# Mixer chunk scores: third level moved to masked copies on the Vector engine, and diagonal-tile assembly moved from the Scalar engine to GpSimd

A Trainium2 kernel in raw Bass, reviewed for correctness before it was run.

## The reference

~~~python
import jax, jax.numpy as jnp
from jax import lax
import numpy as np
D_MODEL = 1024
BATCH = 1
SEQ = 1024
DEPTH = 1
D_MIX = D_MODEL
D_CONV = D_MIX // 2
CONV_GROUPS = 8
CONV_WIDTH = 31
D_HGRN = D_MIX - D_CONV
HGRN_HEADS = 4
HGRN_HEAD_DIM = D_HGRN // HGRN_HEADS
HGRN_CHUNK = 64
D_IN = 2 * D_CONV + 4 * D_HGRN
PEER_HEADS = 8
PEER_KEY_DIM = 256
PEER_N_KEYS = 128
PEER_N_EXPERTS = PEER_N_KEYS * PEER_N_KEYS
PEER_TOPK = 16
PEER_BLOCK = 128
EPS = 1e-6
kernel_name = "hybrid_conv_hgrn2_peer_block"
def rmsnorm(x, g):
    xf = x.astype(jnp.float32)
    xf = xf * lax.rsqrt(jnp.mean(xf * xf, axis=-1, keepdims=True) + EPS)
    return (xf * g.astype(jnp.float32)).astype(x.dtype)
def conformer_conv(a, gate, conv_w, conv_b, norm_g, norm_b):
    bsz, s, _ = a.shape
    h = a * jax.nn.sigmoid(gate)
    h = lax.conv_general_dilated(
        h, conv_w[:, None, :].astype(h.dtype), window_strides=(1,),
        padding=[(CONV_WIDTH - 1, 0)],
        dimension_numbers=('NWC', 'WIO', 'NWC'),
        feature_group_count=D_CONV) + conv_b.astype(h.dtype)
    hf = h.astype(jnp.float32).reshape(bsz, s, CONV_GROUPS, D_CONV // CONV_GROUPS)
    mu = jnp.mean(hf, axis=-1, keepdims=True)
    var = jnp.mean(jnp.square(hf - mu), axis=-1, keepdims=True)
    hf = ((hf - mu) * lax.rsqrt(var + EPS)).reshape(bsz, s, D_CONV)
    hf = hf * norm_g.astype(jnp.float32) + norm_b.astype(jnp.float32)
    return jax.nn.silu(hf).astype(a.dtype)
def _hgrn2_chunk(state, inp):
    q, k, v, log_f = inp
    b = jnp.cumsum(log_f, axis=2)
    inter = jnp.einsum('bhtk,bhkv->bhtv', q * jnp.exp(b), state)
    tri = jnp.tril(jnp.ones((HGRN_CHUNK, HGRN_CHUNK), dtype=bool))
    diff = b[:, :, :, None, :] - b[:, :, None, :, :]
    decay = jnp.exp(jnp.where(tri[:, :, None], diff, -jnp.inf))
    scores = jnp.einsum('bhtk,bhsk,bhtsk->bhts', q, k, decay)
    intra = jnp.einsum('bhts,bhsv->bhtv', scores, v)
    b_last = b[:, :, -1, :]
    state = (jnp.exp(b_last)[..., None] * state
             + jnp.einsum('bhsk,bhsv->bhkv', k * jnp.exp(b_last[:, :, None, :] - b), v))
    return state, inter + intra
def hgrn2(q_in, f_in, i_in, g_in, lb, norm_g):
    bsz, s, _ = q_in.shape
    shp = (bsz, s, HGRN_HEADS, HGRN_HEAD_DIM)
    lbh = lb.reshape(HGRN_HEADS, HGRN_HEAD_DIM)
    z = f_in.astype(jnp.float32).reshape(shp)
    f = lbh + (1.0 - lbh) * jax.nn.sigmoid(z)
    log_f = jnp.log(f)
    k = (1.0 - lbh) * jax.nn.sigmoid(-z)
    q = jax.nn.silu(q_in.astype(jnp.float32)).reshape(shp)
    v = i_in.astype(jnp.float32).reshape(shp)
    nc = s // HGRN_CHUNK
    def to_chunks(t):
        return t.reshape(bsz, nc, HGRN_CHUNK, HGRN_HEADS, HGRN_HEAD_DIM).transpose(1, 0, 3, 2, 4)
    state0 = jnp.zeros((bsz, HGRN_HEADS, HGRN_HEAD_DIM, HGRN_HEAD_DIM), jnp.float32)
    _, o = lax.scan(_hgrn2_chunk, state0,
                    (to_chunks(q), to_chunks(k), to_chunks(v), to_chunks(log_f)))
    o = o.transpose(1, 0, 3, 2, 4).reshape(shp)
    o = o * lax.rsqrt(jnp.mean(o * o, axis=-1, keepdims=True) + EPS)
    o = o.reshape(bsz, s, D_HGRN) * norm_g.astype(jnp.float32)
    o = o * jax.nn.silu(g_in.astype(jnp.float32))
    return o.astype(q_in.dtype)
def peer(xn, w_query, sub_keys, u_tab, v_tab):
    bsz, s, d = xn.shape
    xt = xn.reshape(-1, d)
    t = xt.shape[0]
    q = (xt @ w_query).reshape(t, PEER_HEADS, 2, PEER_KEY_DIM // 2)
    sc = jnp.einsum('thpd,hpnd->thpn', q, sub_keys).astype(jnp.float32)
    s1, i1 = lax.top_k(sc[:, :, 0], PEER_TOPK)
    s2, i2 = lax.top_k(sc[:, :, 1], PEER_TOPK)
    cand = (s1[..., :, None] + s2[..., None, :]).reshape(t, PEER_HEADS, PEER_TOPK * PEER_TOPK)
    top_s, ci = lax.top_k(cand, PEER_TOPK)
    experts = (jnp.take_along_axis(i1, ci // PEER_TOPK, axis=-1) * PEER_N_KEYS
               + jnp.take_along_axis(i2, ci % PEER_TOPK, axis=-1))
    gate = jax.nn.softmax(top_s, axis=-1).astype(xn.dtype)
    nb = t // PEER_BLOCK
    def block(args):
        xb, eb, gb = args
        u = u_tab[eb]
        act = jax.nn.gelu(jnp.einsum('thkd,td->thk', u, xb), approximate=False)
        return jnp.einsum('thk,thkd->td', gb * act, v_tab[eb])
    y = lax.map(block, (xt.reshape(nb, PEER_BLOCK, d),
                        experts.reshape(nb, PEER_BLOCK, PEER_HEADS, PEER_TOPK),
                        gate.reshape(nb, PEER_BLOCK, PEER_HEADS, PEER_TOPK)))
    return y.reshape(bsz, s, d)
def setup_inputs(seed: int = 0) -> dict:
    key = jax.random.key(seed)
    ks = jax.random.split(key, 16)
    f32 = jnp.float32
    nrm = lambda k, shp, sc: jax.random.normal(k, shp, f32) * sc
    return {
        "x": jax.random.normal(ks[0], (BATCH, SEQ, D_MODEL), f32),
        "norm_mix_g": 1.0 + nrm(ks[1], (DEPTH, D_MODEL), 0.02),
        "w_in": nrm(ks[2], (DEPTH, D_MODEL, D_IN), D_MODEL ** -0.5),
        "conv_w": nrm(ks[3], (DEPTH, CONV_WIDTH, D_CONV), CONV_WIDTH ** -0.5),
        "conv_b": nrm(ks[4], (DEPTH, D_CONV), 0.02),
        "conv_norm_g": 1.0 + nrm(ks[5], (DEPTH, D_CONV), 0.02),
        "conv_norm_b": nrm(ks[6], (DEPTH, D_CONV), 0.02),
        "hgrn_lb_logits": nrm(ks[7], (DEPTH + 1, D_HGRN), 0.1),
        "hgrn_norm_g": 1.0 + nrm(ks[8], (DEPTH, D_HGRN), 0.02),
        "w_out": nrm(ks[9], (DEPTH, D_MIX, D_MODEL), D_MIX ** -0.5),
        "norm_ffn_g": 1.0 + nrm(ks[10], (DEPTH, D_MODEL), 0.02),
        "peer_w_query": nrm(ks[11], (DEPTH, D_MODEL, PEER_HEADS * PEER_KEY_DIM), D_MODEL ** -0.5),
        "peer_sub_keys": nrm(ks[12], (DEPTH, PEER_HEADS, 2, PEER_N_KEYS, PEER_KEY_DIM // 2),
                             (PEER_KEY_DIM // 2) ** -0.5),
        "peer_u": nrm(ks[13], (DEPTH, PEER_N_EXPERTS, D_MODEL), D_MODEL ** -0.5),
        "peer_v": nrm(ks[14], (DEPTH, PEER_N_EXPERTS, D_MODEL), 0.5),
        "final_norm_g": 1.0 + nrm(ks[15], (D_MODEL,), 0.02),
    }
def reference(x, norm_mix_g, w_in, conv_w, conv_b, conv_norm_g, conv_norm_b, hgrn_lb_logits,
              hgrn_norm_g, w_out, norm_ffn_g, peer_w_query, peer_sub_keys, peer_u, peer_v,
              final_norm_g):
    lb_all = jnp.cumsum(jax.nn.softmax(hgrn_lb_logits.astype(jnp.float32), axis=0), axis=0)
    splits = [D_CONV, 2 * D_CONV, 2 * D_CONV + D_HGRN, 2 * D_CONV + 2 * D_HGRN,
              2 * D_CONV + 3 * D_HGRN]
    h = x
    for l in range(DEPTH):
        xn = rmsnorm(h, norm_mix_g[l])
        proj = xn @ w_in[l]
        a, a_gate, qh, fh, ih, gh = jnp.split(proj, splits, axis=-1)
        y_conv = conformer_conv(a, a_gate, conv_w[l], conv_b[l], conv_norm_g[l], conv_norm_b[l])
        y_hgrn = hgrn2(qh, fh, ih, gh, lb_all[l], hgrn_norm_g[l])
        h = h + jnp.concatenate([y_conv, y_hgrn], axis=-1) @ w_out[l]
        h = h + peer(rmsnorm(h, norm_ffn_g[l]), peer_w_query[l], peer_sub_keys[l],
                     peer_u[l], peer_v[l])
    return rmsnorm(h, final_norm_g)
_drawn_inputs = setup_inputs
def setup_inputs(seed=0):
    import zlib
    import numpy as np
    out = dict(_drawn_inputs(seed))
    spreads = {}
    factors = {}
    for name, (base, spread) in spreads.items():
        noise = np.random.default_rng([zlib.crc32(name.encode()), seed]).standard_normal(out[name].shape)
        drawn = base * np.exp(spread * noise) if base else spread * noise
        out[name] = __import__('jax').numpy.asarray(drawn.astype(out[name].dtype))
    for name, factor in factors.items():
        out[name] = (out[name] * factor).astype(out[name].dtype)
    return out
~~~

## The kernel before

This version passed the check below.

Parts that the change does not touch are left out, as marked.

~~~python
from contextlib import ExitStack
import concourse.bass as bass
from concourse import mybir
from concourse.bass import IndirectOffsetOnAxis, ds
P = 128
T = 1024
D = 1024
TB = T // P
KC = D // P
HALF = 512
NH = T // HALF
CG = 4
TAPS = 31
PAD = TAPS - 1
GROUP = 64
CHUNK = 64
LEVELS = 6
HEADS = 8
HP = 2 * HEADS
NK = 128
TOPK = 16
SEL = HEADS * TOPK
GATHERED = 2
DENSE = TB - GATHERED
TD = DENSE * P
DHALF = TD // 2
GT = 32
CPG = 4
GROUPS = NK // CPG
PIECES = CPG
NSTAT = 16
EPS = 1e-6
BASE = 1
FOUR = 4
NEG = -3.0e38
XS = 16.0
WS = 256.0
BACK = 1.0 / (XS * WS)
ALU = mybir.AluOpType
ACT = mybir.ActivationFunctionType
# ... lines 41 to 45 left out
AX = mybir.AxisListType
PAR = {}
# ... lines 48 to 52 left out
NPAR = _at
EARLY_BANK = 4
# ... lines 55 to 57 left out
class Ring:
# ... lines 59 to 65 left out
    def high(self, act, s, turn):
        act.wait_ge(self.w_in[s], 16 * turn + 16)
        act.activation(self.wh[:, s, :], self.wf[:, s, :], ACT.Copy, scale=WS)
        act.activation(self.wf[:, s, :], self.wf[:, s, :], ACT.Copy, scale=WS).then_inc(self.w_hi, 1)
    def low(self, pool, s, item):
        pool.wait_ge(self.w_hi, item + (self.base + 1))
        pool.tensor_tensor(self.wl[:, s, :], self.wf[:, s, :], self.wh[:, s, :], ALU.subtract).then_inc(self.w_lo, 1)
    def first_load(self, sp, table):
        for s in range(2):
# ... lines 75 to 85 left out
EARLY_X = 2
# ... lines 87 to 89 left out
class NormSplit:
# ... lines 91 to 100 left out
    def out(self, t, u):
        return slice(4 * u, 4 * u + 4), slice(t * P, (t + 1) * P)
    def bank(self, t, u):
        return self.psum[:, self.banks[(2 * t + u) % 4], :]
    def square(self, act, t):
# ... lines 106 to 112 left out
    def high(self, act, t):
        for u in range(2):
            k, cols = self.out(t, u)
            act.wait_ge(self.tp_done, 2 * (self.first + t) + u + 1)
            act.activation(self.xh[:, k, cols], self.bank(t, u).rearrange("p (k n) -> p k n", k=4),
                           ACT.Copy).then_inc(self.hi_ok, 1)
    def mean(self, dve, t):
        dve.wait_ge(self.sq_done, self.first + t + 1)
# ... lines 121 to 146 left out
def hybrid_block(nc, x, const_f, const_b, const_m, const_e, params, mix_g, ffn_g, w_stream, w_v, w_out, w_q,
                 keys, u_t, u_rows, v_t, final_g, out, gates, acts, normed):
    top = ExitStack()
    with top:
        def sb(ctx, name, shape, dt):
            return ctx.enter_context(nc.sbuf_tensor(name, shape, dt))
        def sems(name):
            return top.enter_context(nc.semaphore(name))
        psum = top.enter_context(nc.psum_tensor("psum", [P, 8, HALF], F32))
# ... lines 156 to 209 left out
class Head:
# ... lines 211 to 234 left out
    def high_weight(self, act, c):
        act.wait_ge(self.w_ok, c + 1)
        act.activation(self.w_first[0][:, c, :], self.at[:, 0, c, :], ACT.Copy).then_inc(self.w_hi, 1)
    def low_weight(self, pool, c):
        pool.wait_ge(self.w_hi, c + 1)
        pool.tensor_tensor(self.w_first[1][:, c, :], self.at[:, 0, c, :], self.w_first[0][:, c, :],
                           ALU.subtract).then_inc(self.w_lo, 1)
    def load_gates(self, sp, g, par):
        sp.dma_start(self.gt[:, par, :, :, :].rearrange("p b c t -> p b (c t)"),
# ... lines 244 to 256 left out
def mixer(nc, ctx, sb, sems, norms, psum, x, x_in, gain_in, spare, small, region_x, y, region_k, region_w, ident, group_mean, stat, const_b, const_m,
# ... lines 258 to 287 left out
    pad_ok = sems("pad_ok")
    lb_step = sems("lb_step")
    lb_exp = sems("lb_exp")
    ln_ok = sems("ln_ok")
    key_ok = sems("key_ok")
    conv = sems("conv")
    GATES, AS, F, Q, G = (0, 2), (1, 3), (4, 6), (6, 8), (8, 10)
    STREAM = (0, 2, 1, 3)
    BEFORE_V, V_ITEMS = F[0], KC // 2
    V_FIRST = 2 * BEFORE_V
    V_TURNS = TB // 4
    def item(turn, s, before_v):
        return 2 * turn + s + (0 if before_v else V_ITEMS)
    in_glu = glu[:, :, :].rearrange("p c n -> p (c n)")[:, 0:8 * CG * P].rearrange(
        "p (i h t) -> p i h t", i=8, h=CG)
    hg_rest = hg_flat[:, :].rearrange("p (i h t) -> p i h t", i=6, h=CG)
    lev = [in_glu[:, i] for i in range(LEVELS)]
    k_end, q_beg = in_glu[:, LEVELS], in_glu[:, LEVELS + 1]
    near_k, near_q = (hg_rest[:, i] for i in range(2))
    att, k_end_t = (hg_rest[:, 2 + i] for i in range(2))
    state = [hg_rest[:, 4 + i] for i in range(2)]
    decay = sb(ctx, "hg_decay", [P, CG, 2], F32)
    LV = LEVELS + 1
    TINY, HUGE = 1e-34, 1e34
    SCORE = (0, 1, 6)
    NS = len(SCORE)
    G_BANK = 7
    G_FIRST, G_SECOND = 3, 5
    g_mm, g_out = sems("gate_mm"), sems("gate_out")
    def gate_half(n):
        c, h = divmod(n, NH)
        return G[0] + c // 2, c % 2, c, slice(h * HALF, (h + 1) * HALF)
    def unit(buf, n):
        c, h = divmod(n, NH)
        return buf[:, c, h * HALF:(h + 1) * HALF]
    C_BANK = SCORE[1]
    c_mm, c_ok = sems("center_mm"), sems("center_ok")
    init = sems("hg_init")
    x_sub, x_exp, q_mul = sems("x_sub"), sems("x_exp"), sems("q_mul")
    sc_mm, sc_ok = sems("sc_mm"), sems("sc_ok")
    kt_mm, kt_ok = sems("kt_mm"), sems("kt_ok")
    u_mm, s_ok, o_mm, o_ok = sems("u_mm"), sems("s_ok"), sems("o_mm"), sems("o_ok")
    BY_BLOCKS = 3
    CENTER_AT = 2
    TILE = 32
    LC = LV + 1
    near_att = sb(ctx, "hg_near", [P, CG, TILE], F32)
    near_m = sb(ctx, "hg_near_m", [P, LEVELS + 1, TILE], I32)
    LAST_QUERY = (1, 1)
    LAST_BANK = 3
    def bank(i):
        return psum[:, i, :].rearrange("p (h t) -> p h t", h=CG)
    def blocks(l):
        hs = CHUNK >> l
        for first in range(0, P, 2 * hs if l < BY_BLOCKS else TILE):
            if l < BY_BLOCKS:
                t = slice(first + hs, first + 2 * hs)
                yield slice(first, first + hs), t, t if l < 2 else slice(hs, 2 * hs)
            else:
                tile = slice(first, first + TILE)
                yield tile, tile, slice(0, TILE)
    def seg(ap, n):
        return ap.rearrange("p h (s i) -> p h s i", i=n)
    with nc.Block() as blk:
        @blk.sync
        def _(sp):
            def load(turn, s):
                ring.load(sp, s, w_stream[ds(turn * 2 + s, 1), :, :])
            ring.first_load(sp, w_stream)
            for i in range(EARLY_X, TB // 2):
                load_pair(sp, y, x, x_in, i)
            sp.dma_start(cm[:, :], const_m).then_inc(masks_in, 16)
            for turn in range(1, BEFORE_V):
                for s in range(2):
                    sp.wait_ge(w_lo, BASE + item(turn, s, True) - 1)
                    ring.load(sp, s, w_stream[2 * STREAM[turn] + s:2 * STREAM[turn] + s + 1, :, :])
            for j in range(V_ITEMS):
                sp.wait_ge(w_lo, BASE + V_FIRST + j - 1)
                sp.dma_start(wf[:, j % 2, :], w_v[j, :, :]).then_inc(w_in[j % 2], 16)
            with sp.Fori(BEFORE_V, Q[0] + 1) as turn:
                for s in range(2):
                    sp.wait_ge(w_lo, BASE + item(turn, s, False) - 1)
                    load(turn, s)
            def put(j):
                sp.wait_ge(wo_lo, j + 1)
                sp.dma_start(stash[j, :, 0:HALF], wo_h[:, j % 2, :].bitcast(F32)).then_inc(wo_out[j % 2], 16)
                sp.dma_start(stash[KC + j, :, 0:HALF], wo_l[:, j % 2, :].bitcast(F32)).then_inc(wo_out[j % 2], 16)
            for j in range(KC):
                if j >= 2:
                    put(j - 2)
                sp.dma_start(wo_raw[:, j % 2, :], w_out[j * P:(j + 1) * P, :]).then_inc(wo_in[j % 2], 16)
            put(KC - 2)
            put(KC - 1)
            with sp.Fori(Q[0] + 1, G[0] + 1) as turn:
                for s in range(2):
                    sp.wait_ge(w_lo, BASE + item(turn, s, False) - 1)
                    load(turn, s)
            for s in range(2):
                sp.wait_ge(w_lo, BASE + item(G[0], s, False) + 1)
                ring.load(sp, s, w_stream[2 * (G[0] + 1) + s:2 * (G[0] + 1) + s + 1, :, :])
            for i in range(2):
                sp.wait_ge(wo_out[i], 32 * (KC // 2))
        @blk.tensor
        def _(pe):
            begin(pe, proj)
            def first_turn(s, h, start, end):
                b, cols = 2 * s + h, slice(h * HALF, (h + 1) * HALF)
                if start == 0:
                    pe.wait_ge(w_lo, BASE + s + 1)
                    pe.wait_ge(norm.lo_ok, TB * (h + 1))
                    pe.wait_ge(proj_out[b], BASE)
# ... lines 399 to 405 left out
            def turns(first, end, before_v, skip=0):
                with pe.Fori(first, end) as turn:
                    for s in range(2):
                        pe.wait_ge(w_lo, BASE + item(turn, s, before_v) + 1)
                        for h in range(NH):
                            b = 2 * s + h
# ... lines 412 to 433 left out
            turns(BEFORE_V, F[1], False)
            pe.wait_ge(w_lo, BASE + V_FIRST + V_ITEMS)
            for t in range(TB):
                a, cols = psum[:, t % 4, :], slice(t * P, (t + 1) * P)
# ... lines 438 to 449 left out
            def gate_part(n, first, end):
                turn, s, _, cols = gate_half(n)
                if first == 0:
                    pe.wait_ge(w_lo, BASE + item(turn, s, False) + 1)
                    if n:
                        pe.wait_ge(g_out, n)
# ... lines 456 to 463 left out
            for n in range(TB):
                v_blk = val[:, n, :].rearrange("p (h t) -> p h t", h=CG)
                for l in range(LV):
                    keys, queries = (lev[l], lev[l]) if l < LEVELS else (near_k, near_q)
                    pe.wait_ge(q_mul, BASE + n * (LV + 2) + (l + 1))
                    pe.wait_ge(sc_ok, BASE + n * LC + max(l + 1 - NS, 0))
                    if n and SCORE[l % NS] == C_BANK:
                        pe.wait_ge(c_ok, n)
# ... lines 472 to 475 left out
                    last.then_inc(sc_mm, 1)
                pe.wait_ge(q_mul, BASE + n * (LV + 2) + (LV + 1))
                pe.wait_ge(kt_ok, BASE + n)
                for hh in range(CG):
# ... lines 480 to 490 left out
                last.then_inc(u_mm, 1)
                pe.wait_ge(sc_ok, BASE + n * LC + LV)
                pe.matmul(psum[:, C_BANK, :], group_mean, unit(y, n), start=True, stop=True).then_inc(c_mm, 1)
                gate_part(n, G_FIRST, G_SECOND)
                pe.wait_ge(sc_ok, BASE + n * LC + LC)
                pe.wait_ge(o_ok, BASE + n)
                for hh in range(CG):
                    pe.matmul(bank(5)[:, hh, :], v_blk[:, hh, :], att[:, hh, :], start=(hh == 0), stop=False,
                              skip_group_check=True)
                pe.wait_ge(q_mul, BASE + n * (LV + 2) + (LV + 2))
                pe.wait_ge(s_ok, BASE + n)
                for hh in range(CG):
# ... lines 503 to 507 left out
        def _(act):
# ... lines 509 to 547 left out
            for j in range(V_ITEMS):
                act.wait_ge(w_in[j % 2], 16 * (BEFORE_V + j // 2) + 16)
                act.activation(wvh[:, 2 * j:2 * j + 2, :], wf[:, j % 2, :].rearrange("p (a n) -> p a n", a=2),
                               ACT.Copy, scale=WS)
                act.activation(wf[:, j % 2, :], wf[:, j % 2, :], ACT.Copy, scale=WS).then_inc(w_hi, 1)
            slices(AS[1], 0, None, 2, False)
            with act.Fori(*F) as turn:
                slices(turn, F[0], forget, 2, False)
            for t in range(TB):
                act.wait_ge(proj[t % 4], BASE + F[1] + t // 4 + 1)
                act.activation(val[:, t, :], psum[:, t % 4, :], ACT.Copy, scale=BACK).then_inc(proj_out[t % 4], 1)
                act.wait_ge(wo_in[t % 2], 16 * (t // 2) + 16)
                if t >= 2:
                    act.wait_ge(wo_out[t % 2], 32 * (t // 2))
                act.activation(wo_h[:, t % 2, :], wo_raw[:, t % 2, :], ACT.Copy, scale=WS)
                act.activation(wo_raw[:, t % 2, :], wo_raw[:, t % 2, :], ACT.Copy, scale=WS).then_inc(wo_hi, 1)
            act.wait_ge(lb_step, BASE + 7)
            for b in range(4):
# ... lines 566 to 571 left out
            def outputs(n):
                act.wait_ge(o_mm, BASE + n + 1)
                act.activation(y[:, 4:8, ds(n * P, P)], bank(5), ACT.Copy)
                act.activation(logf[:, :, ds(n * P, P)], bank(5), ACT.Square).then_inc(o_ok, 1)
            def centered(n):
                act.wait_ge(c_mm, n + 1)
                act.activation(unit(y, n), psum[:, C_BANK, :], ACT.Copy)
                act.activation(key[:, :, ds(n * P, P)], bank(C_BANK), ACT.Square).then_inc(c_ok, 1)
            def gates(n):
                _, _, c, cols = gate_half(n)
                act.wait_ge(g_mm, n + 1)
                act.activation(gte[:, c, cols], psum[:, G_BANK, :], ACT.Copy, scale=BACK).then_inc(g_out, 1)
            def levels(n):
                b_blk = logf[:, :, ds(n * P, P)]
                if n == 0:
                    act.wait_ge(conv, BASE + CG * TAPS + CG)
                for hh in range(CG):
                    last = act.activation(k_end[:, hh, :], b_blk[:, hh, :], ACT.Exp, scale=-1.0,
                                          bias=b_blk[:, hh, P - 1:P])
                last.then_inc(x_exp, 1)
                for l in range(LEVELS):
                    hs = CHUNK >> l
                    act.wait_ge(x_sub, BASE + n * LV + (l + 1))
                    a = seg(lev[l], 2 * hs)
                    act.activation(a[:, :, :, 0:hs], a[:, :, :, 0:hs], ACT.Exp, scale=-1.0)
                    act.activation(a[:, :, :, hs:2 * hs], a[:, :, :, hs:2 * hs], ACT.Exp).then_inc(x_exp, 1)
                    if n and l == CENTER_AT:
                        centered(n - 1)
                act.wait_ge(x_sub, BASE + n * LV + LV)
                act.activation(near_k, near_q, ACT.Exp, scale=-1.0)
                act.activation(near_q, near_q, ACT.Exp).then_inc(x_exp, 1)
            def last_queries():
                turn = Q[0] + 1
                for s in range(2):
                    for h in range(NH):
                        if (s, h) == LAST_QUERY:
                            levels(0)
                        b = 2 * s + h
                        act.wait_ge(proj[b], BASE + V_TURNS + turn + 1)
                        silu_to(qry)(psum[:, b, :], turn * 2 + (s - 2 * Q[0]), h).then_inc(proj_out[b], 1)
                    if s == 0:
                        high(turn + 1, s, False)
            def decays(n, first):
                b_blk = logf[:, :, ds(n * P, P)]
                if first:
                    last_queries()
                else:
                    levels(n)
                if not first:
                    outputs(n - 1)
                    gates(n - 1)
                act.wait_ge(o_mm, BASE + n)
                act.activation(q_beg, b_blk, ACT.Exp).then_inc(x_exp, 1)
                act.wait_ge(s_ok, BASE + n)
                act.activation(decay[:, :, 0:1], b_blk[:, :, P - 1:P], ACT.Exp).then_inc(x_exp, 1)
                for l in range(BY_BLOCKS):
                    act.wait_ge(sc_mm, BASE + n * LV + (l + 1))
                    for s, t, to in blocks(l):
                        out = att if l < 2 else near_att
                        last = act.activation(out[s, :, to], bank(SCORE[l % NS])[s, :, to], ACT.Copy)
                    last.then_inc(sc_ok, 1)
                if n == 0:
                    ring.high(act, 1, first_g)
                if n in (NH, 2 * NH):
                    ring.high(act, n // NH - 1, first_g + 1)
                act.wait_ge(kt_mm, BASE + n + 1)
                act.wait_ge(u_mm, BASE + n)
                act.activation(k_end_t, bank(2), ACT.Copy).then_inc(kt_ok, 1)
                act.wait_ge(sc_ok, BASE + n * LC + LV)
                for first in range(0, P, TILE):
                    tile = slice(first, first + TILE)
                    last = act.activation(att[tile, :, tile], near_att[tile, :, :], ACT.Copy)
                last.then_inc(sc_ok, 1)
            first_g = (V_ITEMS + 2 * G[0]) // 2
            for n in range(TB):
                decays(n, n == 0)
            centered(TB - 1)
            outputs(TB - 1)
            gates(TB - 1)
        @blk.gpsimd
        def _(pool):
            begin(pool, [ring.w_lo, pad_ok, key_ok])
            def low(turn, s, before_v):
                ring.low(pool, s, item(turn, s, before_v))
            pool.memset(glu[:, :, 0:PAD], 0.0).then_inc(pad_ok, 1)
            pool.dma_start(restart[:, :], const_b[:, P * 8:P * 8 + T]).then_inc(restart_in, 16)
            for s in range(2):
                ring.low(pool, s, s)
            pool.wait_ge(restart_in, 16)
            pool.memset(restart[:, :].rearrange("p (b i) -> p b i", i=P)[:, :, CHUNK:CHUNK + 1],
                        1.0).then_inc(pad_ok, 1)
            with pool.Fori(1, BEFORE_V) as turn:
                for s in range(2):
                    low(turn, s, True)
            for j in range(V_ITEMS):
                pool.wait_ge(w_hi, BASE + V_FIRST + j + 1)
                pool.tensor_tensor(wvl[:, 2 * j:2 * j + 2, :], wf[:, j % 2, :].rearrange("p (a n) -> p a n", a=2),
                                   wvh[:, 2 * j:2 * j + 2, :], ALU.subtract).then_inc(w_lo, 1)
            with pool.Fori(BEFORE_V, F[1] + 1) as turn:
                for s in range(2):
                    low(turn, s, False)
            for j in range(KC):
                pool.wait_ge(wo_hi, j + 1)
                pool.tensor_tensor(wo_l[:, j % 2, :], wo_raw[:, j % 2, :], wo_h[:, j % 2, :],
                                   ALU.subtract).then_inc(wo_lo, 1)
            pool.wait_ge(lb_step, BASE + 7)
            for b in range(4):
                pool.wait_ge(proj_out[b], BASE + F[1])
            for c in range(CG):
                pool.tensor_scalar(key[:, c, :], key[:, c, :], omlb[:, c:c + 1], 1.0,
                                   ALU.mult, ALU.mult).then_inc(key_ok, 1)
            with pool.Fori(F[1] + 1, G[0]) as turn:
                for s in range(2):
                    low(turn, s, False)
            for i in range(2):
                pool.wait_ge(wo_out[i], 32 * (KC // 2))
            pool.memset(att, 0.0)
            pool.memset(near_att[:, :, :], 0.0)
            pool.memset(state[0], 0.0).then_inc(init, 1)
            ring.low(pool, 0, item(G[0], 0, False))
            for n in range(TB):
                if n == 0:
                    ring.low(pool, 1, item(G[0], 1, False))
                if n in (NH, 2 * NH):
                    s = n // NH - 1
                    ring.low(pool, s, item(G[0] + 1, s, False))
            pool.tensor_scalar(hgrn_gain, param("hgrn_g"), XS, None, ALU.mult)
        @blk.vector
        def _(dve):
            begin(dve, [lb_step, conv])
            dve.tensor_tensor(group_mean, ident, group_mean, ALU.subtract)
            l0, l1 = param("lb0"), param("lb1")
            dve.tensor_tensor(tmp[0], l0, l1, ALU.max).then_inc(lb_step, 1)
            dve.wait_ge(lb_step, BASE + 1)
            dve.tensor_tensor(tmp[1], l0, tmp[0], ALU.subtract).then_inc(lb_step, 1)
            dve.tensor_tensor(tmp[4], l1, tmp[0], ALU.subtract).then_inc(lb_step, 1)
            dve.wait_ge(lb_exp, BASE + 1)
            dve.tensor_tensor(tmp[5], tmp[2], tmp[3], ALU.add).then_inc(lb_step, 1)
            dve.wait_ge(lb_step, BASE + 4)
            dve.reciprocal(tmp[0], tmp[5]).then_inc(lb_step, 1)
            dve.wait_ge(lb_step, BASE + 5)
            dve.tensor_tensor(lb, tmp[2], tmp[0], ALU.mult).then_inc(lb_step, 1)
            dve.tensor_tensor(omlb, tmp[3], tmp[0], ALU.mult).then_inc(lb_step, 1)
            for i in range(TB + 2):
                if i < TB:
                    norm.mean(dve, i)
                if i == 1:
                    dve.wait_ge(gain_in, 16)
                if 1 <= i <= TB:
                    norm.scale(dve, i - 1)
                if i >= 2:
                    norm.low(dve, i - 2)
            def gated(pair, s):
                turn = AS[pair]
                for h in range(NH):
                    b = 2 * s + h
                    dve.wait_ge(proj_out[b], BASE + turn)
                    dve.wait_ge(proj[b], BASE + turn + 1)
                    a = glu[:, 2 * pair + s, PAD + h * HALF:PAD + (h + 1) * HALF]
                    dve.scalar_tensor_tensor(out=a, in0=psum[:, b, :], scalar=BACK, in1=a, op0=ALU.mult,
                                             op1=ALU.mult).then_inc(proj_out[b], 1)
            cw, cbias = param("conv_w"), param("conv_b")
            def total(c):
                return psum[:, 4 + 2 * (c % 2):6 + 2 * (c % 2), :].rearrange("p a n -> p (a n)")
            def taps(pair, start, end):
                first = pair * 2 * TAPS
                with dve.Fori(start, end) as tap:
                    for i in range(2):
                        c = 2 * pair + i
# ... lines 741 to 777 left out
            def exponents(n):
                b_blk = logf[:, :, ds(n * P, P)]
                if n:
                    dve.wait_ge(sc_mm, BASE + n * LV)
                for l in range(LV):
                    hs = CHUNK >> l
                    bs = seg(b_blk, 2 * hs)
                    ref = bs[:, :, :, hs - 1:hs].to_broadcast([P, CG, P // (2 * hs), 2 * hs])
                    to = lev[l] if l < LEVELS else near_q
                    dve.tensor_tensor(seg(to, 2 * hs), bs, ref, ALU.subtract).then_inc(x_sub, 1)
            def intra(n):
                q_blk = qry[:, :, ds(n * P, P)]
                k_blk = key[:, :, ds(n * P, P)]
                for l in range(LEVELS):
                    hs = CHUNK >> l
                    dve.wait_ge(x_exp, BASE + n * (LV + 3) + (l + 2))
                    a = seg(lev[l], 2 * hs)[:, :, :, 0:hs]
                    dve.tensor_tensor(a, a, seg(k_blk, 2 * hs)[:, :, :, 0:hs], ALU.mult)
                    a = seg(lev[l], 2 * hs)[:, :, :, hs:2 * hs]
                    dve.tensor_tensor(a, a, seg(q_blk, 2 * hs)[:, :, :, hs:2 * hs], ALU.mult).then_inc(q_mul, 1)
                dve.wait_ge(x_exp, BASE + n * (LV + 3) + (LV + 1))
                dve.scalar_tensor_tensor(out=near_k, in0=near_k, scalar=HUGE, in1=k_blk, op0=ALU.min, op1=ALU.mult)
                dve.scalar_tensor_tensor(out=near_q, in0=near_q, scalar=TINY, in1=q_blk, op0=ALU.max,
                                         op1=ALU.mult).then_inc(q_mul, 1)
                dve.tensor_tensor(k_end, k_end, k_blk, ALU.mult).then_inc(q_mul, 1)
                for l in range(BY_BLOCKS, LV):
                    dve.wait_ge(sc_mm, BASE + n * LV + (l + 1))
                    dve.wait_ge(sc_ok, BASE + n * LC + l)
                    dve.memset(decay[:, 0:1, 1:2], 0.0)
                    mask = near_m[:, l - 1:l, :].to_broadcast([P, CG, TILE])
                    dve.copy_predicated(near_att[:, :, :], mask, bank(SCORE[l % NS])[:, :, 0:TILE]).then_inc(sc_ok, 1)
                dve.wait_ge(x_exp, BASE + n * (LV + 3) + (LV + 2))
                dve.tensor_tensor(q_beg, q_beg, q_blk, ALU.mult).then_inc(q_mul, 1)
            def states(n):
                dve.wait_ge(u_mm, BASE + n + 1)
                dve.wait_ge(s_ok, BASE + n)
                dve.wait_ge(x_exp, BASE + n * (LV + 3) + (LV + 3))
                dve.wait_ge(o_mm, BASE + n)
                for hh in range(CG):
# ... lines 817 to 848 left out
def project_out(nc, ctx, sb, sems, norms, psum, region_x, y, region_k, region_w, shared, param, const_e, stash, ident, stat,
# ... lines 850 to 858 left out
    QUARTERS = HALF // P
    QUARTER = P // QUARTERS
    TILES = [slice(QUARTER * q, QUARTER * (q + 1)) for q in range(QUARTERS)]
    ROWS = [slice(QUARTER * q, QUARTER * q + NSTAT) for q in range(QUARTERS)]
# ... lines 863 to 869 left out
    ORDER = [*range(CG, 2 * CG), *range(CG)]
    UNITS = [(c, h) for h in range(NH) for c in ORDER]
    PER_HALF = len(ORDER)
# ... lines 873 to 886 left out
    with nc.Block() as blk:
# ... lines 888 to 906 left out
        def _(pe):
# ... lines 908 to 925 left out
            def first_query(start, end):
                if start == 0:
                    begin(pe, [q_mm], FOUR)
                    pe.wait_ge(ring.w_lo, FOUR + 1)
                    pe.wait_ge(n.lo_ok, 2 * (n.first + TB // 2))
                    pe.wait_ge(h_ok, 2 * TB - 3)
# ... lines 932 to 1084 left out
def queries(nc, ctx, sb, sems, psum, xh, xl, ring, q_mm, w_q, next_ring, u_t, keys, scores):
# ... lines 1086 to 1094 left out
    PAIRS = HP // 2
# ... lines 1096 to 1099 left out
    with nc.Block() as blk:
        @blk.sync
        def _(sp):
            sp.dma_start(kt[:, :, :], keys).then_inc(k_in, 16)
            with sp.Fori(1, PAIRS) as pair:
                for s in range(2):
                    sp.wait_ge(w_lo, FOUR + 2 * pair + s - 1)
                    ring.load(sp, s, w_q[ds(pair * 2 + s, 1), :, :])
            sp.wait_ge(w_lo, FOUR + HP)
            next_ring.first_load(sp, u_t)
        @blk.tensor
        def _(pe):
            begin(pe, [s_mm], FOUR)
            def body(pair):
                for s in range(2):
                    pe.wait_ge(w_lo, FOUR + 2 * pair + s + 1)
                    for h in range(NH):
                        b = 2 * s + h
# ... lines 1118 to 1147 left out
        def _(act):
            begin(act, [q_hi], FOUR)
            def body(pair, next_high):
                for s in range(2):
                    for h in range(NH):
# ... lines 1153 to 1157 left out
                        if isinstance(pair, int) and pair == 0 and b == 0:
                            act.wait_ge(k_in, 16)
                            act.activation(kh[:, :, :], kt[:, :, :], ACT.Copy, scale=WS).then_inc(k_hi, 1)
                    next_high(act, s, pair + 1)
            body(0, ring.high)
# ... lines 1163 to 1202 left out
def select_and_activate(nc, ctx, sb, sems, psum, scores, ident, iota16, const_b, xh, xl, ring, u_t, gates, acts, rows,
                        row_gate, dot, normed, u_rows, head):
    PICK = 8
    PICKED = PICK * TB
    OCT = 8
    LANES = 2
    QUAD = OCT // 2
    ROWS = OCT // LANES
    SPREAD = TD // OCT // 2
    LEAD = 4
    ALONE = NK - PICKED - LEAD - SPREAD
    LOOP = 4
    FIRST_G = PICKED + LEAD
    LAST_G = FIRST_G + SPREAD
# ... lines 1217 to 1232 left out
    SLOT_ROWS = SEL // (NK - PICKED)
    RING = LOOP
    FEW, MANY = 2, 4
    FEW_TURNS, ALL_TURNS = 3, TB
    AHEAD = FEW * (FEW_TURNS - 1) + MANY * (ALL_TURNS - FEW_TURNS)
    FIRST_TILE = SEL // SLOT_ROWS
    SWITCH = (FIRST_TILE - AHEAD - LEAD) // LOOP
# ... lines 1240 to 1251 left out
    WIDE, NARROW = 4, 4
    CANDS = WIDE * TOPK + (TOPK - WIDE) * NARROW
# ... lines 1254 to 1276 left out
    STEPS = 26
    CAND_DONE = 17
    EXP_IN = 19
# ... lines 1280 to 1320 left out
    with nc.Block() as blk:
        @blk.sync
        def _(sp):
# ... lines 1324 to 1331 left out
            def spread(s, par, n, j):
                first = isinstance(n, int) and n == 0 and j == 0
                pick(s, par, n, j, loaded=j % 2 == 0 and not first)
                if j % 2 == 1:
# ... lines 1336 to 1338 left out
                    sp.dma_start(gates[ds(2 * n + u, 1), :, :].rearrange("a p n -> (a p) n"),
                                 tile[:, u, :, :].rearrange("p c t -> p (c t)")).then_inc(g_st[u], 16)
            def alone(s, par, j):
                if j >= ALONE - 2:
# ... lines 1343 to 1402 left out
        def _(act):
# ... lines 1404 to 1409 left out
            def pick(s, par, n, j, slot=None):
                if n is not None and j == 0:
                    after(act, step, STEPS * n - STEPS + CAND_DONE)
                    act.activation(sc[:, :, :], scores[:, ds(n, 1), :, :].rearrange("p a h n -> p (a h) n"),
                                   ACT.Copy).then_inc(sc_in, 1)
                half = half_pick(n, j)
                gelu(s, par, 0, half)
# ... lines 1417 to 1427 left out
            def keep_selection(n):
# ... lines 1429 to 1431 left out
                act.activation(picks[:, :, ds(n * P - P, P)],
                               psum[:, 7, 0:2 * P].rearrange("p (a t) -> p a t", a=2), ACT.Copy).then_inc(tp_ok, 1)
                act.activation(gate[:, ds(n * P - P, P)], psum[:, 7, 2 * P:3 * P], ACT.Copy).then_inc(tp_ok, 1)
            def spread(s, par, n, j):
                half = half_spread(n, j)
                for h in range(2):
# ... lines 1438 to 1443 left out
                    for b in range(2):
                        at = OCT * (o % 4) + 4 * b
                        act.activation(tile[:, u, :, at:at + 4].rearrange("p c t -> p t c"),
                                       psum[:, 4 + 2 * r + b, :].rearrange("p (t c) -> p t c", t=4),
                                       ACT.Copy).then_inc(g_ok, 1)
                ring.high(act, par, half + 1)
            begin(act, [tp_ok], 2)
# ... lines 1451 to 1456 left out
        def _(pool):
# ... lines 1458 to 1475 left out
            def few(s, par, n, j):
                pick(s, par, n, j, groups=FEW)
            def gather(group, index, slot, tile, used):
                after(pool, step_ok, 2 * group)
                after(pool, row_used, used)
                pool.tensor_tensor(p_spare[:, 0:1], zero[:, :], zero[:, :], ALU.add)
                pool.tensor_copy(step_rows[:, index, :],
                                 rows[:, tile, ds(SLOT_ROWS * group - SEL * tile, SLOT_ROWS)]).then_inc(step_ok, 1)
                pool.wait_ge(step_ok, 2 * group + 1)
                pool.tensor_tensor(p_spare[:, 1:2], zero[:, :], zero[:, :], ALU.add).then_inc(step_ok, 1)
                for j in range(SLOT_ROWS):
                    pool.indirect_dma_start(row[slot * SLOT_ROWS + j], None, u_rows,
                                            IndirectOffsetOnAxis(step_rows[:, index, j:j + 1], 0)).then_inc(
                                                row_in[slot], 16)
            def gather_next(q, slot, tile):
                gather(q + AHEAD, slot, slot, tile, SLOT_ROWS * q + SLOT_ROWS * (AHEAD - RING + 1))
            def spread(s, par, n, j, tile=0):
                gather_next(LOOP * n + (j + LEAD + 2), (j + 2) % RING, tile)
                ring.low(pool, par, s + 2)
# ... lines 1495 to 1510 left out
        def _(dve):
            def take(group, slot, seen, tile):
                after(dve, dot_ok, group)
                dve.wait_ge(row_in[slot], seen)
# ... lines 1515 to 1521 left out
            def take_ahead(n, groups):
# ... lines 1523 to 1526 left out
                for k in range(groups):
                    first = 1 if k < FEW else FEW_TURNS
                    take(taken + k, 2 + k, 32 * n - 32 * (first - 1), 0)
            def take_next(q, slot, turn, tile):
                seen = 32 * turn + (32 if slot < 2 else 32 * ALL_TURNS)
                take(q + AHEAD, slot, seen, tile)
# ... lines 1533 to 1648 left out
            dve.wait_ge(pre, 2 * GATHERED + 3)
            def turn(n, tile):
                for j in range(LOOP):
                    octet(n, 2 * j)
# ... lines 1653 to 1668 left out
def combine(nc, ctx, sb, sems, psum, h_acc, region_y, buffers, u_rows, v_t, normed, rows, row_gate, dot,
# ... lines 1670 to 1678 left out
    O = 2 * DENSE
    PAIRS = DENSE
    acc = [psum[:, 4 + 2 * i:6 + 2 * i, :].rearrange("p a n -> p (a n)") for i in range(GATHERED)]
    PHASE = GROUPS // 2
    U_ONE, V_FIRST = 5, 5
    V_ONE, V_LAST = SEL // PHASE, SEL // PHASE - V_FIRST
    U_DONE = SEL - PHASE * U_ONE
    PLAN_U = [(kind, k) for kind, n in (("u", U_ONE), ("first", V_FIRST)) for k in range(n)]
    PLAN_V = [("one", 0), ("one", 1), ("first", 0), ("one", 2), ("one", 3), ("first", 1), ("one", 4), ("one", 5),
              ("first", 2), ("one", 6), ("one", 7)]
    SHARE_U, SHARE_V = (2, 2, 2, 2, 1, 1), (2, 2, 2, 2, 2, 1)
    CHUNKS_U, CHUNKS_V = ((0, 3), (3, 6), (6, 8), (8, 10)), ((0, 3), (3, 6), (6, 9), (9, 11))
    N_U, N_V = len(PLAN_U), len(PLAN_V)
    assert N_U == U_ONE + V_FIRST == sum(SHARE_U) and N_V == V_ONE + V_LAST == sum(SHARE_V)
    BOTH = max(N_U, N_V)
# ... lines 1694 to 1700 left out
    TOLD = 2 + len(CHUNKS_U)
# ... lines 1702 to 1709 left out
    TILES = [*range(GATHERED, TB - 1), *range(GATHERED), TB - 1]
    SHARE_LAST, EARLY_TAKES = (2, 2, 2, 2, 1, 0), 2
# ... lines 1712 to 1726 left out
    BANKS, POOL_LOW, EARLY_LOW = 4, 2, 3
# ... lines 1728 to 1745 left out
    with nc.Block() as blk:
        @blk.sync
        def _(sp):
            def body(g, par, half, of_u):
# ... lines 1750 to 1752 left out
                if not ahead:
                    for st in head.ge_st:
                        sp.wait_ge(st, 16 * NK // 2)
                    sp.wait_ge(w_lo, CPG * g - CPG)
                    head.load_gates(sp, g, par)
                    head.load_acts(sp, g, par)
# ... lines 1759 to 1772 left out
        def _(pe):
            def body(g, par, half, of_u):
                if is_first(g):
                    pe.wait_ge(w_lo, CPG)
                    for c in range(CPG):
                        pe.wait_ge(v_hi, c + 1)
# ... lines 1779 to 2057 left out
def kernel(**inputs):
# ... lines 2059 to 2063 left out
    args = [nc.dram_tensor(n, a.shape, mybir.dt.from_np(a.dtype), kind="ExternalInput").ap()
            for n, a in arrays.items()]
    args.append(nc.dram_tensor("out_0_dram", (T, D), F32, kind="ExternalOutput").ap())
    args.append(nc.dram_tensor("gates_dram", (TD // GT, P, NK * GT), F32, kind="Internal").ap())
    args.append(nc.dram_tensor("acts_dram", (NK, P, TD), F32, kind="Internal").ap())
    args.append(nc.dram_tensor("normed_dram", (GATHERED, P, D), F32, kind="Internal").ap())
# ... lines 2070 to 2073 left out
~~~

## The change

The change takes work off the Scalar engine in the HGRN block loop. With `BY_BLOCKS = 2`, level 2 is computed as full 32×32 diagonal tiles and merged into `near_att` by the Vector engine's `copy_predicated`, as the finer levels already were. The copy of `near_att` into the diagonal of `att` becomes four `pool.tensor_copy` calls, each counted on `sc_ok`, and `LC` grows to `LV + P // TILE` to match. The Scalar engine no longer waits for the last level before it starts the next block.

~~~diff
--- before.py
+++ after.py
@@ -326,12 +326,12 @@
     x_sub, x_exp, q_mul = sems("x_sub"), sems("x_exp"), sems("q_mul")
     sc_mm, sc_ok = sems("sc_mm"), sems("sc_ok")
     kt_mm, kt_ok = sems("kt_mm"), sems("kt_ok")
     u_mm, s_ok, o_mm, o_ok = sems("u_mm"), sems("s_ok"), sems("o_mm"), sems("o_ok")
-    BY_BLOCKS = 3
+    BY_BLOCKS = 2
     CENTER_AT = 2
     TILE = 32
-    LC = LV + 1
+    LC = LV + P // TILE
     near_att = sb(ctx, "hg_near", [P, CG, TILE], F32)
     near_m = sb(ctx, "hg_near_m", [P, LEVELS + 1, TILE], I32)
     LAST_QUERY = (1, 1)
     LAST_BANK = 3
@@ -341,9 +341,9 @@
         hs = CHUNK >> l
         for first in range(0, P, 2 * hs if l < BY_BLOCKS else TILE):
             if l < BY_BLOCKS:
                 t = slice(first + hs, first + 2 * hs)
-                yield slice(first, first + hs), t, t if l < 2 else slice(hs, 2 * hs)
+                yield slice(first, first + hs), t, t
             else:
                 tile = slice(first, first + TILE)
                 yield tile, tile, slice(0, TILE)
     def seg(ap, n):
@@ -626,23 +626,17 @@
                 act.activation(decay[:, :, 0:1], b_blk[:, :, P - 1:P], ACT.Exp).then_inc(x_exp, 1)
                 for l in range(BY_BLOCKS):
                     act.wait_ge(sc_mm, BASE + n * LV + (l + 1))
                     for s, t, to in blocks(l):
-                        out = att if l < 2 else near_att
-                        last = act.activation(out[s, :, to], bank(SCORE[l % NS])[s, :, to], ACT.Copy)
+                        last = act.activation(att[s, :, to], bank(SCORE[l % NS])[s, :, to], ACT.Copy)
                     last.then_inc(sc_ok, 1)
                 if n == 0:
                     ring.high(act, 1, first_g)
                 if n in (NH, 2 * NH):
                     ring.high(act, n // NH - 1, first_g + 1)
                 act.wait_ge(kt_mm, BASE + n + 1)
                 act.wait_ge(u_mm, BASE + n)
                 act.activation(k_end_t, bank(2), ACT.Copy).then_inc(kt_ok, 1)
-                act.wait_ge(sc_ok, BASE + n * LC + LV)
-                for first in range(0, P, TILE):
-                    tile = slice(first, first + TILE)
-                    last = act.activation(att[tile, :, tile], near_att[tile, :, :], ACT.Copy)
-                last.then_inc(sc_ok, 1)
             first_g = (V_ITEMS + 2 * G[0]) // 2
             for n in range(TB):
                 decays(n, n == 0)
             centered(TB - 1)
@@ -691,11 +685,18 @@
             ring.low(pool, 0, item(G[0], 0, False))
             for n in range(TB):
                 if n == 0:
                     ring.low(pool, 1, item(G[0], 1, False))
+                    pool.wait_ge(w_lo, BASE + item(G[0], 1, False) + 1)
                 if n in (NH, 2 * NH):
                     s = n // NH - 1
                     ring.low(pool, s, item(G[0] + 1, s, False))
+                    pool.wait_ge(w_lo, BASE + item(G[0] + 1, s, False) + 1)
+                for i in range(P // TILE):
+                    tile = slice(TILE * i, TILE * i + TILE)
+                    pool.wait_ge(sc_ok, BASE + n * LC + LV + i)
+                    pool.tensor_copy(att[tile, :, tile], near_att[tile, :, :]).then_inc(sc_ok, 1)
+            pool.wait_ge(sc_ok, BASE + TB * LC)
             pool.tensor_scalar(hgrn_gain, param("hgrn_g"), XS, None, ALU.mult)
         @blk.vector
         def _(dve):
             begin(dve, [lb_step, conv])
~~~

## The check

The check is the build for the chip, then a run in the instruction-level simulator with its race detector on. The run must end, and the outputs must be finite and agree with the reference within bounds. The ways it can end:

A. it passes
B. a data race: two accesses to the same memory (SBUF, PSUM or DRAM) that nothing orders, a PSUM bank conflict among them
C. a semaphore race: a wait that different increments can meet, or an increment or clear that is not ordered with a wait and can change what the wait sees
D. deadlock or hang: instructions wait on each other for ever, whether the build finds the cycle, the simulator stops, or the run times out
E. NaN or inf turns up in an output or on the way
F. wrong values: finite, but they differ from the reference by more than the check allows
G. a read of memory that was never written or still holds another tile's data, or an access out of bounds
H. the build refuses the kernel: no space, an operand or instruction that the hardware rules do not allow, or a check of the builder such as low-precision accumulation
I. the chip stops the program with an error

## The review, before the run

**`sc_ok` counts.** Per block the Scalar engine adds 2 (levels 0 and 1), the Vector engine 5 (levels 2 to 6) and GpSimd 4. That is 11, and `LC = 7 + 4 = 11`. The increments form one chain:
- The Vector engine waits `BASE + n * LC + l`, so level 2 needs both Scalar increments.
- GpSimd copy `i` waits `n * LC + LV + i`.
- Block n+1's first increment follows `sc_mm`, which PE gives only after `sc_ok >= BASE + (n + 1) * LC`.

No wait can be met by a foreign increment.

**`att`.** Levels 0 and 1 write off-diagonal blocks and GpSimd writes the four diagonal tiles, so the regions are disjoint. PE reads after `BASE + n * LC + LC`. Block n+1's writers sit behind block n+1's `sc_mm`, which follows block n's reads in PE order.

**`near_att`.** The Vector engine's first write in block n+1 follows all four GpSimd reads of block n. The zero memset must already precede the Scalar engine's level-0 write to `att`, and the Vector engine's level 2 follows that through `sc_ok`. The lower triangle keeps its zeros.

**PSUM.** Level 2 is in bank 6. PE's level 5 reuses it after `n * LC + 3`, which is now the Vector engine's level-2 read. `c_mm` in bank 1 still waits for `LV`. `blocks(2)` now yields four full tiles, so the predicated read of `[:, :, 0:TILE]` finds every element written. Unmasked products are finite because both exponents are at most zero.

**The Scalar engine runs ahead.** It loses its wait for `LV`, so each next write needs another guard:
- `k_end` is guarded by `kt_mm >= n + 1`.
- `lev` and `near_k` are guarded by `x_sub`, whose producer waited `sc_mm` for the whole earlier block.
- `q_beg` is guarded by `o_mm`, and `decay` by `s_ok`.
- `logf` in `outputs` is guarded by `o_mm`, and `key` in `centered` by `c_mm`, which itself follows `LV`.

**Deadlock.** GpSimd now interleaves ring work with copies.
- At n=0 `ring.low(pool, 1, ...)` needs `ring.high(act, 1, first_g)`, which comes after levels 0 and 1 only.
- At n=2 and n=4 the Scalar engine's `ring.high` needs outputs of n-1, whose GpSimd copies are already issued.
- The SP loads for the second gate turn need `w_lo` at 21 and 22 above BASE, both reached at n=0.

No cycle exists.

**`w_lo` self-waits.** `item(G[0], 1, False) + 1 = 22`, then 23 and 24. Each equals the count that GpSimd has just produced. With these and the chained `sc_ok` waits, GpSimd finishes one operation before starting the next on other partitions. That meets the Trainium skill "GPSIMD Engine Reference", which says consecutive Pool instructions are no barrier between cores.

**GpSimd operands.** Both are SBUF, with partition starts 0, 32, 64 and 96 and a free shape of 4×32. No PSUM is touched. The late `hgrn_gain` write has no reader shown in this block.

**Least trusted.** The mask for level 2, `near_m[:, l - 1:l, :]`, now uses index 1, and the code that fills it is not shown. If only indices 2 to 5 were right, the 16×16 contributions would be lost or wrong. The tile holds `LEVELS + 1` masks. Levels 3 to 5 (half sizes 8, 4, 2) already use indices 2 to 4, so index 1 is naturally half size 16. The hidden PE matmul lines must also follow `blocks(l)` without a literal level; levels 3 to 6 already run that path in banks 0, 1 and 6.

Chances: A 0.87, B 0.03, C 0.02, D 0.02, E 0.005, F 0.04, G 0.005, H 0.01, I 0.

Forecast: A

## The result

The version passed the check. It also gave the right result on a Trainium2 chip.

## An earlier try

An earlier version of this change failed with a data race:

~~~text
RaceCondition: Serialization hazard (Pool instruction with Q7 core 2 reading SBUF partitions 32-47 then Pool instruction with Q7 core 0 reading SBUF partitions 32-47): the earlier instruction is Pool instruction #46 and engine Pool is only synchronized with Pool instructions through #44 when the current instruction issues; two Q7 cores both reading, or both writing, the same 16 SBUF partitions at the same time can corrupt data and hang the Pool engine (seen on trn2 hardware). Make the Pool engine wait for the earlier instruction's completion before it issues the current one.
Earlier instruction:
I-3013 :  PL TensorTensor wait:S[w_hi]>=23 out=[dt.float16@w_low_set+1024:[[2048, 128], [1, 1024]]] in=[dt.float32@w_ring_set+1024:[[2048, 128], [1, 1024]], dt.float16@w_high_set+1024:[[2048, 128], [1, 1024]]] op=AluOpType.subtract  update:S[w_lo]++1
Current instruction:
I-3016 :  PL TensorCopy out=[dt.float32@hg_rest_set+99360:[[3072, 32], [128, 4], [1, 32]]] in=[dt.float32@hg_near_set+4096:[[128, 32], [1, 128]]] 
~~~

From that version to this one:

~~~diff
--- before.py
+++ after.py
@@ -324,19 +324,19 @@
     c_mm, c_ok = sems("center_mm"), sems("center_ok")
     init = sems("hg_init")
     x_sub, x_exp, q_mul = sems("x_sub"), sems("x_exp"), sems("q_mul")
     sc_mm, sc_ok = sems("sc_mm"), sems("sc_ok")
     kt_mm, kt_ok = sems("kt_mm"), sems("kt_ok")
     u_mm, s_ok, o_mm, o_ok = sems("u_mm"), sems("s_ok"), sems("o_mm"), sems("o_ok")
     BY_BLOCKS = 2
     CENTER_AT = 2
     TILE = 32
-    LC = LV + 1
+    LC = LV + P // TILE
     near_att = sb(ctx, "hg_near", [P, CG, TILE], F32)
     near_m = sb(ctx, "hg_near_m", [P, LEVELS + 1, TILE], I32)
     LAST_QUERY = (1, 1)
     LAST_BANK = 3
     def bank(i):
         return psum[:, i, :].rearrange("p (h t) -> p h t", h=CG)
     def blocks(l):
         hs = CHUNK >> l
         for first in range(0, P, 2 * hs if l < BY_BLOCKS else TILE):
@@ -680,26 +680,28 @@
             for i in range(2):
                 pool.wait_ge(wo_out[i], 32 * (KC // 2))
             pool.memset(att, 0.0)
             pool.memset(near_att[:, :, :], 0.0)
             pool.memset(state[0], 0.0).then_inc(init, 1)
             ring.low(pool, 0, item(G[0], 0, False))
             for n in range(TB):
                 if n == 0:
                     ring.low(pool, 1, item(G[0], 1, False))
+                    pool.wait_ge(w_lo, BASE + item(G[0], 1, False) + 1)
                 if n in (NH, 2 * NH):
                     s = n // NH - 1
                     ring.low(pool, s, item(G[0] + 1, s, False))
-                pool.wait_ge(sc_ok, BASE + n * LC + LV)
-                for first in range(0, P, TILE):
-                    tile = slice(first, first + TILE)
-                    last = pool.tensor_copy(att[tile, :, tile], near_att[tile, :, :])
-                last.then_inc(sc_ok, 1)
+                    pool.wait_ge(w_lo, BASE + item(G[0] + 1, s, False) + 1)
+                for i in range(P // TILE):
+                    tile = slice(TILE * i, TILE * i + TILE)
+                    pool.wait_ge(sc_ok, BASE + n * LC + LV + i)
+                    pool.tensor_copy(att[tile, :, tile], near_att[tile, :, :]).then_inc(sc_ok, 1)
+            pool.wait_ge(sc_ok, BASE + TB * LC)
             pool.tensor_scalar(hgrn_gain, param("hgrn_g"), XS, None, ALU.mult)
         @blk.vector
         def _(dve):
             begin(dve, [lb_step, conv])
             dve.tensor_tensor(group_mean, ident, group_mean, ALU.subtract)
             l0, l1 = param("lb0"), param("lb1")
             dve.tensor_tensor(tmp[0], l0, l1, ALU.max).then_inc(lb_step, 1)
             dve.wait_ge(lb_step, BASE + 1)
             dve.tensor_tensor(tmp[1], l0, tmp[0], ALU.subtract).then_inc(lb_step, 1)
~~~

## Which parts matter

Each of these was run through the same check:

- the change without its part at lines 640 to 644 (from `act.wait_ge(sc_ok, BASE + n * LC + LV)`) of the kernel before: failed with a data race ("RaceCondition: Single-core race (core 0) / WRITE(hg_rest) without proper synchronization with prior op WRITE(hg_rest) which is Activation instruction #164, but this WRITE is only synchronized with Activation instructions through #162. / Prior Instruction I-2586 : ACT Activation wait:S[sc_ok]>=8 out=[dt.float32@hg_rest_set+1024:[[3072, 32], [128, 4], [1, 32]]] in=[dt.float32@hg_near_set:[[128, 32], [1, 128]], 0, 1, 0] func=ActivationFunctionType.Copy ")
- the change without its part at lines 695 to 695 (from `if n in (NH, 2 * NH):`) of the kernel before: passed the check
- the change without its part at lines 698 to 698 (from `pool.tensor_scalar(hgrn_gain, param("hgrn_g"), XS, None, ALU.mult)`) of the kernel before: deadlocked ("DeadlockException: Deadlock detected! / simulate(): machine quiescent with 16 timeline(s) still parked — deadlock: /   core 0 I-1086: parked on SemWait { wait: SyncWait { sync_type: semaphore, id: 158, ant_name: Some("sc_ok"), wait_mode: sem_ge_imm, wait_value: Some(12), wait_reg: None }, receive_overhead_ns: 12 }")

## Why

**The GpSimd copies and the ring work.** This was the riskiest place, and the earlier try failed there. That version waited once for `BASE + n * LC + LV`, then issued four `pool.tensor_copy` calls back to back.

The race message can be placed from its numbers:
- The earlier instruction waits `w_hi` >= 23. `ring.low` waits `item + (self.base + 1)`, so with a base of 1 the item is 21. That is `item(G[0], 1, False)` at n=0: 2·8 + 1 + 4.
- The current instruction reads `hg_near_set+4096`. With 128 elements per row this is partition 32, so it is the second tile copy.
- The checker has Q7 core 2 reading partitions 32-47 for the 128-partition subtract and Q7 core 0 reading them for the copy. In the copy that starts at partition 32, partitions 32-47 thus go to another core than in the operation that starts at 0 and spans all 128 partitions.

The first copy, on partitions 0-31, was not reported.

In this version copy `i` waits `BASE + n * LC + LV + i` and increments `sc_ok` itself. The second copy therefore waits for the first to complete. The first copy comes after the subtract in Pool order, so its completion on all cores also covers the subtract.

The run without the `w_lo` wait at n=0 passed. At n=0 the chain is therefore enough for the check, and that wait is an extra guard. The `w_lo` wait at n=2 and n=4, and the last `pool.wait_ge(sc_ok, BASE + TB * LC)`, were not left out alone: not run.

**The opposite order, copies then subtract.** At n=2 and n=4, `ring.low` follows the copies of block n-1. It waits for `w_hi` from `ring.high`, which the Scalar engine issues after `sc_mm` of block n. PE gives that only after `sc_ok` has reached `BASE + n * LC`, so those copies are complete.

**Counts.** Each block adds 2 (Scalar engine), 5 (Vector engine) and 4 (GpSimd), which is 11, and `LC = LV + P // TILE` is 7 + 4 = 11. The run without the GpSimd copies deadlocked with a waiter at `sc_ok` >= 12. In code order, PE at n=0 passes its level loop and then reaches `pe.wait_ge(sc_ok, BASE + n * LC + LC)`, which is 12. The copies that should supply counts 9 to 12 stand in the Pool loop and were absent, so the count stopped at 8. The message does not name the engine, but this is the first PE wait with that value. Four increments with `LC` left at 8 would let the next block's waits pass early: not run.

**One writer for the diagonal.** The run that kept the Scalar copies beside the GpSimd ones failed with a race on writes to `hg_rest`. The earlier write named there is the Scalar copy waiting `sc_ok` >= 8. The move needs both halves.

**`near_att` across blocks.** The Vector engine's first write in block n+1 waits `BASE + n * LC + l` with that block's n and l=2, which needs all four copies of block n.

**Banks.** PE's level 5 reuses level 2's bank after count 3, which is now the Vector engine's level-2 read.

**Not settled.** Level 2 now reads mask index 1 of `near_m`. The code that fills it is left out. The passing result shows the values agree, not how they got there. The `BY_BLOCKS`, `LC` and `blocks` edits were not tested apart.

## On a chip

The chip run gave the right result, but it does not prove that every timing of the Q7 cores is safe, because such overlaps depend on when each core finishes. This rests on the tool message, which says two cores on the same partitions "can corrupt data and hang the Pool engine", and on the skill page "GPSIMD Engine Reference", which says consecutive Pool instructions do not hold the cores together. No run above shows whether the unguarded earlier try would have gone wrong on the chip.

## The review in hindsight

The forecast of A was right. The deciding step was the paragraph on self-waits: "GpSimd finishes one operation before starting the next on other partitions". That is the hazard on which the earlier try failed, and the chained `sc_ok` waits close it. The count of 11 against `LC` was also right, and the run without the copies confirms that the chain needs them.

Three points were left open. The review credited the `w_lo` waits and the chain together, which was not wrong, but did not ask which one was needed. At n=0 the second copy already waits for the first, which follows the subtract in Pool order, and the run without that `w_lo` wait passed.

It also did not name the form of the hazard that the tool reports. The reported case was two cores reading the same partitions, because the checker gives partitions 32-47 of the second copy to core 0 and those of the subtract to core 2. The review did not say what the last `sc_ok` wait is for either; it stands between the last copy, which starts at partition 96, and a later Pool operation.

## What to carry to other kernels

When work moves to GpSimd in slices that start at different partitions, check every earlier Pool instruction that is not yet known complete, not only the one just before, for partitions that another Q7 core may still be reading while this one reads them, or writing while this one writes them, and put a completion wait or an explicit drain between them. The check also passed without the `w_lo` wait at n=0, where the first slice starts at partition 0 and the later slices wait for it; that variant is not reported as run on a chip, and a first slice that starts elsewhere has to be checked against the older Pool work itself. When the number of increments per block changes, recount them against the stride in every wait, and remove the old writer in the same change.
